# A change to a kernel

A Trainium2 kernel in raw Bass. Each change is traced through the code before it is run; then its result is given, and at the end why.

## The inputs

From the reference program:

~~~python
D_MODEL = 1024
BATCH = 1
SEQ = 512
DEPTH = 2
CHUNK = 64
N_META = 16
META_PAD = CHUNK - N_META
N_A_LAYERS = DEPTH // 2
N_B_LAYERS = DEPTH - N_A_LAYERS
ROPE_THETA = 10000.0
NORM_EPS = 1e-6
NEG_INF = -1e30
RET_HEADS = 4
RET_QK_DIM = D_MODEL // RET_HEADS
RET_V_DIM = 2 * RET_QK_DIM
RET_QK_WIDTH = RET_HEADS * RET_QK_DIM
RET_VAL_WIDTH = RET_HEADS * RET_V_DIM
RET_IN_WIDTH = 2 * RET_QK_WIDTH + 2 * RET_VAL_WIDTH
SWA_HEAD_DIM = 64
SWA_Q_HEADS = D_MODEL // SWA_HEAD_DIM
SWA_KV_HEADS = 4
SWA_GROUP = SWA_Q_HEADS // SWA_KV_HEADS
SWA_WINDOW = 128
WINDOW_CHUNKS = SWA_WINDOW // CHUNK
KV_WIDTH = SWA_KV_HEADS * SWA_HEAD_DIM
N_GROUPS = 4
EXPERTS_PER_GROUP = 4
N_EXPERTS = N_GROUPS * EXPERTS_PER_GROUP
EXPERT_FF = 256
TOP_K_INNER = 2
kernel_name = "yoco_retention_swa_sink_hier_moe"
_drawn_inputs = setup_inputs
def setup_inputs(seed: int = 0) -> dict:
    key = jax.random.key(seed)
    ks = jax.random.split(key, 24)
    f32 = jnp.float32
    def nrm(k, shape, fan_in):
        return jax.random.normal(k, shape, f32) * (fan_in ** -0.5)
    def gain(k, shape):
        return 1.0 + 0.02 * jax.random.normal(k, shape, f32)
    return {
        "x": jax.random.normal(ks[0], (BATCH, SEQ, D_MODEL), f32),
        "meta_tokens": jax.random.normal(ks[1], (N_META, D_MODEL), f32),
        "ret_norm": gain(ks[2], (N_A_LAYERS, D_MODEL)),
        "ret_w_in": nrm(ks[3], (N_A_LAYERS, D_MODEL, RET_IN_WIDTH), D_MODEL),
        "ret_w_out": nrm(ks[4], (N_A_LAYERS, RET_VAL_WIDTH, D_MODEL), RET_VAL_WIDTH),
        "kv_norm": gain(ks[5], (D_MODEL,)),
        "kv_w": nrm(ks[6], (D_MODEL, 2 * KV_WIDTH), D_MODEL),
        "kv_b": 0.02 * jax.random.normal(ks[7], (2 * KV_WIDTH,), f32),
        "swa_norm": gain(ks[8], (N_B_LAYERS, D_MODEL)),
        "swa_w_q": nrm(ks[9], (N_B_LAYERS, D_MODEL, SWA_Q_HEADS * SWA_HEAD_DIM), D_MODEL),
        "swa_b_q": 0.02 * jax.random.normal(ks[10], (N_B_LAYERS, SWA_Q_HEADS * SWA_HEAD_DIM), f32),
        "swa_sinks": 0.5 * jax.random.normal(ks[11], (N_B_LAYERS, SWA_Q_HEADS), f32),
        "swa_w_o": nrm(ks[12], (N_B_LAYERS, SWA_Q_HEADS * SWA_HEAD_DIM, D_MODEL), SWA_Q_HEADS * SWA_HEAD_DIM),
        "swa_b_o": 0.02 * jax.random.normal(ks[13], (N_B_LAYERS, D_MODEL), f32),
        "moe_norm": gain(ks[14], (DEPTH, D_MODEL)),
        "moe_w_group": nrm(ks[15], (DEPTH, D_MODEL, N_GROUPS), D_MODEL),
        "moe_w_router": nrm(ks[16], (DEPTH, D_MODEL, N_EXPERTS), D_MODEL),
        "moe_w_gate": nrm(ks[17], (DEPTH, N_EXPERTS, D_MODEL, EXPERT_FF), D_MODEL),
        "moe_w_up": nrm(ks[18], (DEPTH, N_EXPERTS, D_MODEL, EXPERT_FF), D_MODEL),
        "moe_w_down": nrm(ks[19], (DEPTH, N_EXPERTS, EXPERT_FF, D_MODEL), EXPERT_FF),
        "final_norm": gain(ks[20], (D_MODEL,)),
    }
def setup_inputs(seed=0):
    import zlib
    import numpy as np
    out = dict(_drawn_inputs(seed))
    spreads = {}
    factors = {'kv_norm': 6.954,
     'swa_norm': 7.414,
     'swa_b_q': 5.684,
     'swa_sinks': 8.0,
     'final_norm': 8.7,
     'kv_b': 3.83,
     'swa_b_o': 8.0}
    for name, (base, spread) in spreads.items():
        noise = np.random.default_rng([zlib.crc32(name.encode()), seed]).standard_normal(out[name].shape)
        drawn = base * np.exp(spread * noise) if base else spread * noise
        out[name] = __import__('jax').numpy.asarray(drawn.astype(out[name].dtype))
    for name, factor in factors.items():
        out[name] = (out[name] * factor).astype(out[name].dtype)
    return out
~~~

## The kernel

This version passes the check below. Parts that the changes do not touch are left out, as marked.

~~~python
import numpy as np
from contextlib import ExitStack
import concourse.bass as bass
from concourse import mybir
D = 1024
KT = D // 128
SEQ, N_META, CHUNK = 512, 16, 64
POS = N_META + SEQ
NT = SEQ // 128
META = NT
HALF = POS // 2
HEADS, QK, VD = 4, 256, 512
KV_HEADS, HD = 4, 64
# ... lines 14 to 17 left out
BLK = 128
# ... lines 19 to 71 left out
class Fills:
    def __init__(self, full, free):
        self.full, self.free = full, free
        self.total = [0] * 8
        self.at = {}
# ... lines 77 to 85 left out
    def bank(self, name):
        return self.at[name][0]
    def wait_free(self, eng, name, i=0):
        b, n, per = self.at[name]
        if n or not isinstance(i, int):
            eng.wait_ge(self.free[b], i * per + n)
    def wait_full(self, eng, name, i=0):
        b, n, per = self.at[name]
        eng.wait_ge(self.full[b], i * per + (n + 1))
    def wait_read(self, eng, name, i=0):
        b, n, per = self.at[name]
        eng.wait_ge(self.free[b], i * per + (n + 1))
class Steps:
    def __init__(self, eng, sem):
        self.eng, self.sem, self.n, self.i, self.per, self.off = eng, sem, 0, None, 0, 0
# ... lines 101 to 107 left out
    def done(self, ins):
        ins.then_inc(self.sem, 1)
# ... lines 110 to 113 left out
    def wait(self):
        self.eng.wait_ge(self.sem, self.count())
# ... lines 116 to 118 left out
def build(nc, a, out):
    F, I, R = mybir.dt.float32, mybir.dt.int32, mybir.dt.float32r
# ... lines 121 to 123 left out
    with ctx:
        def sem(name):
            return ctx.enter_context(nc.semaphore(name))
        def sb(name, shape, dt=F):
            return ctx.enter_context(nc.sbuf_tensor(name, shape, dt))
        def col0(t):
            return 0 if t == META else N_META + 128 * t
# ... lines 131 to 133 left out
        ident, ones, mean512, tri = (con[:, c:c + 128] for c in (C_ID, C_ONE, C_512, C_TRI))
# ... lines 135 to 141 left out
        ps = ctx.enter_context(nc.psum_tensor("ps", [128, 8, 512], F))
# ... lines 143 to 146 left out
        with ExitStack() as first:
            ring, xT, arena = (first.enter_context(nc.sbuf_tensor(n, shape, F)) for n, shape in shared)
# ... lines 149 to 167 left out
        cv = Carve()
        ret_xn = cv(5, D)
        cv.at = 0
# ... lines 171 to 178 left out
        assert VALUES - ROPE == (KT + 2) * POS
        v_tm = cv(5, VD)
        s_meta, s_t = cv(POS), cv(NT, 512)
        gate = cv(4, POS)
        o_fm, sq = cv(4, POS), cv(4, POS)
        o_pairs = s_t.rearrange("p a b -> p (a b)")[:, 0:2 * POS].rearrange("p (a b) -> p a b", a=2)
# ... lines 185 to 187 left out
        ret_junk = s_t.rearrange("p a b -> p (a b)")[:, 0:D]
# ... lines 189 to 195 left out
        cv = Carve()
        down = cv(RING, 2, D)
        xg = cv(RING, D)
        xgT = cv(RING, KT, 128)
        yo = cv(RING, D)
        moe_junk = [arena[:, VALUES + KT * 512:VALUES + KT * 512 + D], arena[:, cv.at:cv.at + D]]
        cv.at = 5 * D + KT * POS
        gat = cv(5, 2, D)
        next_junk = arena[:, cv.at:cv.at + D]
        th, hid1, hid = cv(RING, FF), cv(FF), cv(RING, FF)
        hidT = cv(2, 128)
        lg = cv(5, 20)
        small = cv(2200)
        xn = cv(5, D)
# ... lines 210 to 225 stand in the diff
        fo = cv(NT, D)
        fin_g = cv(D)
        slot_rows = nc.dram_tensor("slot_rows", (SLOTS, D), F).ap()
        slot_out = nc.dram_tensor("slot_out", (SLOTS, D), F).ap()
        full = [sem(f"bank_full{b}") for b in range(8)]
        free = [sem(f"bank_free{b}") for b in range(8)]
        fl = Fills(full, free)
        w_in = [sem(f"weights_in{s}") for s in range(RING)]
        x_in = [sem(f"x_in_{t}") for t in range(5)]
        piece_in = [[sem(f"w_piece_in{n}_{m}") for m in range(4)] for n in range(2)]
        hi_made, lo_made, x_hi_made, x_lo_made, y_hi_made, y_split = (sem(n) for n in (
            "w_hi_made", "w_lo_made", "x_hi_made", "x_lo_made", "y_hi_made", "y_split"))
        o_summed, sq_summed = sem("outputs_summed"), sem("squares_summed")
        s_const, s_zero, s_zeroed, s_rt, s_gains = (sem(n) for n in (
            "const_in", "zero_made", "slots_zeroed", "ret_tables_in", "gains_in"))
        TILES5 = [META, 0, 1, 2, 3]
        MOE_TILES = [[0, 1, 2, 3, META], [0, 1, 2, 3]]
        A, B, C, E = 0, 2, 4, 6
        def norm_plan(tag, tiles):
            fl.phase([(f"{tag}{t}", 2 * (n % 4)) for n, t in enumerate(tiles)])
        norm_plan("n0_", TILES5)
        def head_plan(z, rounds):
            names = ("Q1", "Q2", "K1", "K2", "MU", "V01", "V23", "V4", "SM", "S01", "S23", "VAR",
                     "G0", "G1", "G2", "G3", "O0", "O1", "O2", "O3")
            fl.phase([(x + z, (A, B, C, E)[n % 4]) for n, x in enumerate(names)
# ... lines 251 to 257 left out
        def moe_plan(l):
            norm_plan(f"m{l}_", MOE_TILES[l])
# ... lines 260 to 266 left out
        moe_plan(0)
        norm_plan("n1_", TILES5)
        t_norm1 = list(fl.total)
        fl.phase([(f"KV{t}", n) for n, t in enumerate(TILES5)])
        fl.phase([("Qa0", 6), ("Qb0", 7)])
        fl.phase([(f"KT{t}", (5, 0, 1, 2, 3)[n]) for n, t in enumerate(TILES5)])
        t_kv = list(fl.total)
        plan = [("QT0", 0)]
        for t in range(NT):
# ... lines 276 to 285 stand in the diff
        def all_read(eng, totals):
            for b in range(8):
                if totals[b]:
                    eng.wait_ge(free[b], totals[b])
        def pair(b):
            return ps[:, b:b + 2, 0:HALF]
        def halves(ap):
            return ap.rearrange("p (g c) -> p g c", g=2)
        def sigs(names, tag):
            return {n: sem(f"{n}{tag}") for n in names.split()}
        nrm = {k: sigs("sq_done var_done rstd_done xn_done", k) for k in ("_r", "_m0", "_s", "_m1", "_f")}
        q_ready, k_ready, gt_done, squared, y_ready, wo_used = (sem(n) for n in (
            "q_ready", "k_ready", "gate_tanh_done", "squared", "y_ready", "w_out_used"))
        mo = [sigs("eg_in eg_out d_in d_out mask_ready eb_ready slot_ready scattered "
                   "tanh_done y_out0 y_out1 y_out2 x_in0 x_in1 x_in2 down_in0 down_in1 down_in2 "
# ... lines 301 to 308 stand in the diff
        dsem_m = [sem(f"dve_steps_moe{l}") for l in range(2)]
        N_M = [0, NBLK[0] + 4]
        N_KV = NBLK[0]
        N_Q, N_O = N_KV + 1, N_KV + 3
        def w_at(n):
            return ring[:, n % RING].rearrange("p (k c) -> p k c", k=KT)
        def w_wait(eng, n, i=0):
            eng.wait_ge(w_in[n % RING], i * 16 + 16 * (n // RING + 1))
        QK_, V_C, G_ = 0, 1, 2
# ... lines 318 to 323 left out
        def piece_arrived(eng, z, i, c, m):
            if c == V_C:
                eng.wait_ge(piece_in[1][m], i * 16 + 32 if z == "r" else 16 * head_of(z, i) + 16)
            else:
                late = 16 if c == G_ else 0
                eng.wait_ge(piece_in[0][m], i * 32 + (48 + late) if z == "r" else 32 * head_of(z, i) + 16 + late)
        def out_piece_arrived(eng, n, m):
            eng.wait_ge(piece_in[1 - n % 2][m], 16 * ((HEADS if n % 2 == 0 else 2 * HEADS) + n // 2 + 1))
        def out_chunk_used(eng, n):
            if n % 2:
                fl.wait_full(eng, f"W{n // 2}_4")
            else:
                eng.wait_ge(wo_used, n // 2 + 1)
        def flat(ap):
            return ap.rearrange("p a b -> p (a b)")
        def view(at, *shape):
            v = small[:, at:at + int(np.prod(shape))]
# ... lines 341 to 343 left out
            return v.rearrange(f"p ({' '.join(names)}) -> p {' '.join(names)}", **dict(zip(names[1:], shape[1:])))
# ... lines 345 to 348 left out
        (_, OV, T1, TOP, EQ, OHG, EG, G44, SEL, M1, M2, OH1, OH2, DX, MA, MB, W1, W2, PRE, C5, NB, Z16, INCL, EB, EBS,
# ... lines 350 to 358 left out
        def block_full(eng, l, b, k, i=0):
            eng.wait_ge(full[b], block_count(l, b, k, i))
        def block_read(eng, l, b, k, i=0):
            eng.wait_ge(free[b], block_count(l, b, k, i))
        def stage(k, i, unit=16):
            return i * unit + unit * (k // RING + 1)
        def block_index(k, i):
            return slice(k, k + 1) if isinstance(i, int) else bass.ds(i * RING + k, 1)
        def outputs_read(eng, n):
            for m in range(4):
                b, at, _ = fl.at[f"O{m}a"]
                per = fl.at[f"O{m}r"][2]
# ... lines 371 to 376 stand in the diff
        def _(sp):
            def chunk(n, src):
                sp.dma_start(ring[:, n % RING], src).then_inc(w_in[n % RING], 16)
            for t in range(NT):
                sp.dma_start(h[:, t, :], a["x"][0, 128 * t:128 * t + 128, :]).then_inc(x_in[t], 16)
            def piece(slot, m, src):
                sp.dma_start(w_raw[slot][:, m].rearrange("p k c -> p (k c)"), src).then_inc(piece_in[slot][m], 16)
            for slot, c in ((0, QK_), (1, V_C)):
                for m in range(4):
                    piece(slot, m, a["w_ret"][0, c, m])
            def head(z, i):
                w = a["w_ret"][1:HEADS]
                for m, last in enumerate(("Q1", "Q2", "K1", "K2")):
# ... lines 390 to 396 left out
                for m in range(4):
                    fl.wait_full(sp, f"G{m}{z}", i)
# ... lines 399 to 408 left out
            def first_weights(l, readers):
# ... lines 410 to 412 left out
                for k in range(RING):
                    sp.dma_start(flat(down[:, k]), a["w_down"][l, k]).then_inc(mo[l][f"down_in{k}"], 16)
# ... lines 415 to 449 left out
            for dst, src in ((stab, a["t_swa"]), (sink_b, a["swa_sinks"][0].partition_broadcast(128)),
# ... lines 451 to 453 left out
                sp.dma_start(dst, src).then_inc(s_swat, 16)
# ... lines 455 to 458 left out
            sp.dma_start(flat(wo_b), a["w_o"][1]).then_inc(wo_b_in, 16)
            first_weights(1, ((0, lambda: fl.wait_full(sp, f"Qa{NT - 1}")), (1, lambda: fl.wait_full(sp, f"Qb{NT - 1}")),
                              (2, lambda: fl.wait_full(sp, f"WO{NT - 1}"))))
# ... lines 462 to 468 left out
            sp.wait_ge(s_out, 16 * NT)
        @block.tensor
        def _(pe):
            mm = nc.tensor.matmul
            def transposed(tag, tiles, src, sig):
                for n, t in enumerate(tiles):
# ... lines 475 to 480 left out
                    last.then_inc(full[b], 1)
# ... lines 482 to 489 left out
            def feature_major_product(name, i, m):
# ... lines 491 to 497 left out
                last.then_inc(full[b], 1)
            def columns(bank, r):
                return ps[0:r, bank, :].rearrange("p (m c) -> p m c", m=4)
            def head_mean(name, total, i):
# ... lines 502 to 505 left out
                last.then_inc(full[b], 1)
            def head(z, i):
# ... lines 508 to 514 left out
                for name, tiles in (("V01", (0, 1)), ("V23", (2, 3)), ("V4", (META,))):
# ... lines 516 to 522 left out
                    last.then_inc(full[b], 1)
                hd = head_of(z, i)
                pe.wait_ge(q_ready, hd * 2 + 2)
                pe.wait_ge(k_ready, hd * 2 + 2)
# ... lines 527 to 532 left out
                last.then_inc(full[b], 1)
                for name, tiles in (("S01", (0, 1)), ("S23", (2, 3))):
# ... lines 535 to 540 left out
                    last.then_inc(full[b], 1)
                if z != "a":
                    pe.wait_ge(sq_summed, hd)
# ... lines 544 to 549 left out
                for m in range(4):
# ... lines 551 to 561 left out
                    last.then_inc(full[b], 1)
# ... lines 563 to 568 left out
            for hf in range(2):
                groups = [(f"W{hf}_01", (0, 1)), (f"W{hf}_23", (2, 3)), (f"W{hf}_4", (META,))]
                for c in range(2):
# ... lines 572 to 574 left out
                    for name, tiles in groups:
# ... lines 576 to 578 left out
                        for g, t in enumerate(tiles):
                            at = slice(col0(t), col0(t) + rows(t))
# ... lines 581 to 585 left out
                        if c == 1:
                            last.then_inc(full[b], 1)
# ... lines 588 to 592 left out
            def experts(l):
                m, tiles = mo[l], MOE_TILES[l]
                transposed(f"m{l}_", tiles, xn, nrm[f"_m{l}"])
                for n, t in enumerate(tiles):
                    fl.wait_read(pe, f"m{l}_{t}")
# ... lines 598 to 602 left out
                last.then_inc(full[0], 1)
# ... lines 604 to 606 left out
                mm(ps[:, 2, 128:128 + n], ones, masks(l)[:, 0:n], start=True, stop=True).then_inc(full[2], 1)
                all_read(pe, t_blocks[l])
                def rows_to_features(k, i):
# ... lines 610 to 615 left out
                    last.then_inc(full[B_ROWS], 1)
                def gate_up(k, i):
# ... lines 618 to 625 left out
                    last.then_inc(full[b], 1)
                def hidden_to_features(k, i):
# ... lines 628 to 631 left out
                    last.then_inc(full[B_HID], 1)
                def down_project(k, i):
                    pe.wait_ge(m[f"down_in{k % RING}"], stage(k, i))
                    block_read(pe, l, B_HID, k, i)
                    for half, b in enumerate((B_YA, B_YB)):
# ... lines 637 to 641 left out
                        last.then_inc(full[b], 1)
# ... lines 643 to 666 left out
            for t in TILES5:
                b = fl.bank(f"KV{t}")
                fl.wait_free(pe, f"KV{t}")
                for k in range(KT):
                    last = mm(ps[0:rows(t), b, :], xTk[:, k, col0(t):col0(t) + rows(t)], w_at(N_KV)[:, k, :],
                              start=(k == 0), stop=(k == KT - 1))
                last.then_inc(full[b], 1)
            def project_q(t):
                for c, name in enumerate((f"Qa{t}", f"Qb{t}")):
                    b = fl.bank(name)
                    w_wait(pe, N_Q + c)
                    fl.wait_free(pe, name)
                    for k in range(KT):
                        last = mm(ps[:, b, :], xT[:, k, col0(t):col0(t) + 128], w_at(N_Q + c)[:, k, :],
                                  start=(k == 0), stop=(k == KT - 1))
                    last.then_inc(full[b], 1)
            project_q(0)
            for n, t in enumerate(TILES5):
                b, r = fl.bank(f"KT{t}"), rows(t)
                fl.wait_free(pe, f"KT{t}")
                pe.wait_ge(kr_ready, n + 1)
                for j in range(KV_HEADS):
                    last = nc.tensor.transpose(ps[:, b, 128 * j:128 * j + r], kr[0:r, n % 2, j, :], ident[0:r, 0:r])
                last.then_inc(full[b], 1)
            all_read(pe, t_kv)
            def transpose_q(t):
                fl.wait_free(pe, f"QT{t}")
                pe.wait_ge(q_rot, t + 1)
                for k in range(KT):
                    last = nc.tensor.transpose(ps[:, k // 4, 128 * (k % 4):128 * (k % 4) + 128],
                                               qr[:, 128 * k:128 * k + 128], ident)
                last.then_inc(full[0], 1)
# ... lines 699 to 756 stand in the diff
                    for k in range(KT):
                        last = mm(ps[:, 4 + c, :], oT1[:, k, :], w[:, k, :],
                                  start=(k == 0), stop=(k == KT - 1))
                last.then_inc(full[4], 1)
            all_read(pe, t_swa)
            experts(1)
        @block.scalar
        def _(act):
            def squares(tiles, sig, junk, ready):
                for n, t in enumerate(tiles):
# ... lines 767 to 772 left out
            act.dma_start(h[0:N_META, META, :], a["meta_tokens"]).then_inc(x_in[META], 16)
            act.dma_start(con[:, :], a["t_con"]).then_inc(s_const, 16)
            act.dma_start(flat(gains[:, :, :]), a["gains"]).then_inc(s_gains, 16)
            act.dma_start(wr[:, :, :, :].rearrange("p a b c -> p (a b c)"), a["w_route"]).then_inc(s_gains, 16)
            act.dma_start(arena[:, ROPE:ROPE + NRT], a["t_ret"]).then_inc(s_rt, 16)
            squares(TILES5, nrm["_r"], ret_junk, lambda t: act.wait_ge(x_in[t], 16))
            def hi_part(slot, to, m):
                nc.scalar.activation(w_hi[to][:, m], w_raw[slot][:, m], ACT.Copy).then_inc(hi_made, 1)
            for n, t in enumerate(TILES5):
                fl.wait_read(act, f"n0_{t}")
                c = slice(col0(t), col0(t) + rows(t))
                nc.scalar.activation(x_hi[:, :, c], xT[:, :, c], ACT.Copy).then_inc(x_hi_made, 1)
# ... lines 785 to 789 left out
            def square_outputs(z, i):
                fl.wait_read(act, "MU" + z, i)
                nc.scalar.activation(flat(sq), flat(o_fm), ACT.Square).then_inc(squared, 1)
            def deviation(z, i):
                b = fl.bank("VAR" + z)
                fl.wait_full(act, "VAR" + z, i)
                nc.scalar.activation(halves(rs), pair(b), ACT.Sqrt, bias=con[:, C_EPS:C_EPS + 1]).then_inc(free[b], 1)
            def head(z, i):
                def copy_outputs(m):
                    b = fl.bank(f"O{m}{z}")
                    fl.wait_full(act, f"O{m}{z}", i)
                    nc.scalar.activation(halves(o_fm[:, m, :]), pair(b), ACT.Copy).then_inc(free[b], 1)
                def clear_slots(j):
                    n = MAXBLK // (2 * HEADS)
                    dst = slot_rows.rearrange("(h j b p) c -> h j p b c", j=2, b=n, p=BLK)
                    dst = dst[1:][bass.ds(i, 1), j].rearrange("a p b c -> p (a b) c") if z == "r" else dst[head_of(z, i), j]
                    act.dma_start(dst, zero.unsqueeze(1).to_broadcast([128, n, D])).then_inc(s_zeroed, 16)
# ... lines 807 to 812 left out
                for name, t, n in (("V01", 0, 2), ("V23", 2, 2)):
                    b = fl.bank(name + z)
                    fl.wait_full(act, name + z, i)
                    nc.scalar.activation(v_tm[:, t:t + n, :], ps[:, b:b + 2, :], ACT.Copy).then_inc(free[b], 1)
# ... lines 817 to 819 left out
                nc.scalar.activation(v_tm[0:N_META, META, :], ps[0:N_META, b, :], ACT.Copy).then_inc(free[b], 1)
# ... lines 821 to 827 left out
                for m in range(4):
                    fl.wait_full(act, f"G{m}{z}", i)
# ... lines 830 to 859 left out
            def experts(l, ready):
# ... lines 861 to 873 left out
                def hidden_of(k, i):
                    block_full(act, l, B_HID, k, i)
                    nc.scalar.activation(flat(hidT), ps[:, B_HID, 0:FF], ACT.Copy).then_inc(free[B_HID], 1)
                def results_of(k, i):
# ... lines 878 to 880 left out
                    nc.scalar.activation(yo[:, j, 0:512], ps[:, B_YA, :], ACT.Copy).then_inc(free[B_YA], 1)
# ... lines 882 to 897 left out
                    block_step(k, 0)
                hidden_of(NBLK[l] - 1, 0)
                results_of(NBLK[l] - 1, 0)
            def after_retention(t):
                for hf in range(2):
                    fl.wait_read(act, f"W{hf}_4" if t == META else f"W{hf}_{'01' if t < 2 else '23'}")
            experts(0, after_retention)
            squares(TILES5, nrm["_s"], next_junk, lambda t: act.wait_ge(mo[0]["gath_used"], TILES5.index(t) + 1))
# ... lines 906 to 914 stand in the diff
            q_out(0)
            for t in range(NT):
                for g in range(2):
                    act.wait_ge(m_ready, 2 * t + g + 1)
                    for hd in range(8 * g, 8 * g + 8):
# ... lines 920 to 933 stand in the diff
        def _(dve):
            V_ = nc.vector
            def low_x(n, t):
                c = slice(col0(t), col0(t) + rows(t))
                dve.wait_ge(x_hi_made, n + 1)
                V_.tensor_tensor(x_lo[:, :, c], xT[:, :, c], x_hi[:, :, c], ALU.subtract).then_inc(x_lo_made, 1)
            def norm_tile(sig, n, t, dst):
                r = rows(t)
                dve.wait_ge(sig["rstd_done"], n + 1)
                V_.tensor_scalar(dst[0:r, t, :], h[0:r, t, :], rstd[0:r, t:t + 1], None, ALU.mult)\
                    .then_inc(sig["xn_done"], 1)
            def gained(dst, b, g, gain, c0, r):
                src = ps[:, b + g, :].rearrange("p (k c) -> p k c", k=4)[:, :, 0:r]
                return V_.tensor_tensor(dst[:, 4 * g:4 * g + 4, c0:c0 + r], src,
                                        gains[:, gain, 4 * g:4 * g + 4].unsqueeze(2).to_broadcast([128, 4, r]), ALU.mult)
            def feature_major(tag, t, gain):
                b = fl.bank(f"{tag}{t}")
                fl.wait_full(dve, f"{tag}{t}")
                gained(xT, b, 0, gain, col0(t), rows(t))
                gained(xT, b, 1, gain, col0(t), rows(t)).then_inc(free[b], 1)
            V_.memset(zero, 0.0).then_inc(s_zero, 1)
            for n, t in enumerate(TILES5):
# ... lines 956 to 968 left out
            def sum_outputs(hd, pairs):
                outputs_read(dve, hd)
                step(V_.tensor_tensor(pairs, o_fm[:, 0:2, :], o_fm[:, 2:4, :], ALU.add))
                V_.tensor_tensor(pairs[:, 0, :], pairs[:, 0, :], pairs[:, 1, :], ALU.add).then_inc(o_summed, 1)
            def sum_squares(z, i):
                dve.wait_ge(squared, i + 1 if z == "r" else {"s": HEADS - 1, "t": HEADS}[z])
                step(V_.tensor_tensor(sq[:, 0:2, :], sq[:, 0:2, :], sq[:, 2:4, :], ALU.add))
                V_.tensor_tensor(sq_sum, sq[:, 0, :], sq[:, 1, :], ALU.add).then_inc(sq_summed, 1)
            def center(z, i):
# ... lines 978 to 981 left out
                last.then_inc(free[b], 1)
            def gated(z, i):
# ... lines 984 to 989 left out
                dst = yT[:, bass.ds(i * 4, 4), :] if z == "r" else yT[:, 4 * before[z]:4 * before[z] + 4, :]
                V_.scalar_tensor_tensor(dst, o_fm, 0.5, gate, ALU.mult, ALU.mult).then_inc(y_ready, 1)
                dve.wait_ge(y_ready, i + 1 if z == "r" else before[z] + 1)
            def head(z, i):
                hd = head_of(z, i)
                if z != "a":
                    sum_outputs(i if z == "r" else HEADS - 2, o_pairs)
                for lo, hi, dst, sig in (("Q1", "Q2", qT, q_ready), ("K1", "K2", kT, k_ready)):
# ... lines 998 to 1002 left out
                    V_.tensor_tensor(halves(tmp[2]), pair(bh), halves(rope_c), ALU.mult).then_inc(free[bh], 1)
                    V_.tensor_tensor(halves(tmp[3]), pair(bl), halves(rope_s), ALU.mult).then_inc(free[bl], 1)
                    step.wait()
                    V_.tensor_tensor(dst[:, 0, :], tmp[0], tmp[1], ALU.subtract).then_inc(sig, 1)
                    fl.wait_read(dve, hi + z, i)
                    fl.wait_read(dve, lo + z, i)
                    V_.tensor_tensor(dst[:, 1, :], tmp[2], tmp[3], ALU.add).then_inc(sig, 1)
                    dve.wait_ge(sig, hd * 2 + 2)
# ... lines 1011 to 1016 left out
                V_.tensor_tensor(halves(s_meta[0:N_META, :]), pair(b)[0:N_META], halves(dec[0:N_META, :]),
                                 ALU.mult).then_inc(free[b], 1)
                for name, tiles in (("S01", (0, 1)), ("S23", (2, 3))):
# ... lines 1020 to 1024 left out
                    last.then_inc(free[b], 1)
                if z != "a":
                    gated(z, i)
                for m in range(4):
                    b = fl.bank(f"G{m}{z}")
                    dve.wait_ge(gt_done, hd * 4 + (m + 1))
                    V_.scalar_tensor_tensor(halves(gate[:, m, :]), halves(gate[:, m, :]), 1.0, pair(b),
                                            ALU.add, ALU.mult).then_inc(free[b], 1)
# ... lines 1033 to 1038 left out
            def split_y(hd):
# ... lines 1040 to 1042 left out
                dve.wait_ge(y_hi_made, hd + 1)
# ... lines 1044 to 1056 left out
            for hf in range(2):
                for name, t, n in ((f"W{hf}_01", 0, 2), (f"W{hf}_23", 2, 2)):
                    b = fl.bank(name)
                    fl.wait_full(dve, name)
                    hh = h[:, t:t + n, 512 * hf:512 * hf + 512]
                    V_.tensor_tensor(hh, ps[:, b:b + 2, :], hh, ALU.add).then_inc(free[b], 1)
# ... lines 1063 to 1067 left out
                hh = h[0:N_META, META, 512 * hf:512 * hf + 512]
                V_.tensor_tensor(hh, ps[0:N_META, b, :], hh, ALU.add).then_inc(free[b], 1)
            def experts(l):
# ... lines 1071 to 1082 left out
                V_.tensor_copy(flat(lg[:, 0:NT, :]), ps[:, 0, 0:20 * NT]).then_inc(free[0], 1)
# ... lines 1084 to 1143 left out
                V_.tensor_tensor(sl, ps[:, 2, 0:16 * nt].rearrange("p (t e) -> p t e", e=16), before[:, 0:nt, :],
                                 ALU.add).then_inc(free[2], 1)
# ... lines 1146 to 1161 left out
                def widen(k, i):
# ... lines 1163 to 1165 left out
                    last.then_inc(free[B_ROWS], 1)
                def hidden(k, i):
# ... lines 1168 to 1170 left out
                    V_.scalar_tensor_tensor(hid[:, j, :], hid1, 0.5, ps[:, b, FF:2 * FF], ALU.mult, ALU.mult)\
                        .then_inc(free[b], 1)
                def results_of(k, i):
# ... lines 1174 to 1176 left out
                    V_.tensor_copy(yo[:, j, 512:1024], ps[:, B_YB, :]).then_inc(free[B_YB], 1)
# ... lines 1178 to 1196 left out
                def combine(t):
# ... lines 1198 to 1201 left out
                    V_.scalar_tensor_tensor(h[0:r, t, :], gat[0:r, t, 1, :], v(W2, nt)[0:r, t:t + 1],
                                            h[0:r, t, :], ALU.mult, ALU.add).then_inc(m["gath_used"], 1)
# ... lines 1204 to 1206 left out
            def kv_features(t):
# ... lines 1208 to 1214 left out
                last.then_inc(free[b], 1)
# ... lines 1216 to 1233 left out
            def rotate_sum(A_, B_, outs):
                step.wait()
                for o in outs:
                    last = V_.tensor_tensor(o, A_.rearrange("p (h c) -> p h c", c=64),
                                            B_.rearrange("p (h c) -> p h c", c=64), ALU.add)
                return last
            for n, t in enumerate(TILES5):
                b, r = fl.bank(f"KV{t}"), rows(t)
# ... lines 1242 to 1244 left out
                V_.tensor_tensor(kvs[0:r, n % 2, :], ps[0:r, b, :], kvb[0:r, :], ALU.add).then_inc(free[b], 1)
# ... lines 1246 to 1250 left out
                rotate_parts(kvs[0:r, n % 2, 0:256], t, r, 4, flat(kA)[0:r], flat(kB)[0:r])
                rotate_sum(flat(kA)[0:r], flat(kB)[0:r],
                           [kr[0:r, n % 2, :, 0:64], kr[0:r, n % 2, :, 64:128]]).then_inc(kr_ready, 1)
            def biased_q(t):
                for c, name in enumerate((f"Qa{t}", f"Qb{t}")):
                    fl.wait_full(dve, name)
                    if c == 0 and t:
                        fl.wait_full(dve, f"QT{t - 1}")
                        dve.wait_ge(q_rot, t)
                    b = fl.bank(name)
                    V_.tensor_tensor(qs[:, 512 * c:512 * c + 512], ps[:, b, :], qb[:, 512 * c:512 * c + 512],
                                     ALU.add).then_inc(free[b], 1)
            def rotate_q(t):
                fl.wait_read(dve, f"Qa{t}")
                fl.wait_read(dve, f"Qb{t}")
                rotate_parts(qs, t, 128, 16, qA, qr)
            def rotated_q(t):
                rotate_sum(qA, qr, [qr.rearrange("p (h c) -> p h c", c=64)]).then_inc(q_rot, 1)
# ... lines 1269 to 1274 stand in the diff
                        b = fl.bank(f"S{t}_{p}")
                        fl.wait_full(dve, f"S{t}_{p}")
                        h0 = head_pair(p)[0]
                        V_.scalar_tensor_tensor(P[:, h0:h0 + 3:2, :], ps[:, b, :].rearrange("p (h k) -> p h k", h=2),
                                                HD ** -0.5, mask, ALU.mult, ALU.add).then_inc(free[b], 1)
                        fl.wait_read(dve, f"S{t}_{p}")
                        step.done(V_.tensor_reduce(mx[:, h0:h0 + 3:2], P[:, h0:h0 + 3:2, :], X, ALU.max))
# ... lines 1282 to 1308 stand in the diff
                fl.wait_full(dve, f"WO{t}")
                dve.wait_ge(bo_added, t + 1)
                V_.tensor_tensor(h[:, t, :], flat(ps[:, 4:6, :]), h[:, t, :], ALU.add).then_inc(free[4], 1)
            combine = experts(1)
            dve.wait_ge(fin_in, 16)
            for n in range(NT + 1):
                if n < NT:
                    combine(n)
                if n:
                    t = n - 1
                    dve.wait_ge(nrm["_f"]["rstd_done"], t + 1)
                    V_.scalar_tensor_tensor(fo[:, t, :], h[:, t, :], rstd[:, t:t + 1], fin_g, ALU.mult, ALU.mult)\
                        .then_inc(fin_done, 1)
        @block.gpsimd
        def _(pool):
            G = nc.gpsimd
            def deviations(tiles, sig):
                for n, t in enumerate(tiles):
                    r = rows(t)
                    pool.wait_ge(sig["sq_done"], n + 1)
                    G.tensor_scalar(var[0:r, t:t + 1], ss[0:r, t:t + 1], 1.0 / D, EPS, ALU.mult, ALU.add)\
                        .then_inc(sig["var_done"], 1)
                    pool.wait_ge(sig["var_done"], n + 1)
                    G.tensor_tensor(rstd[0:r, t:t + 1], var[0:r, t:t + 1], con[0:r, C_NH:C_NH + 1], ALU.pow)\
# ... lines 1333 to 1335 left out
            def low_piece(slot, to, m, number):
                pool.wait_ge(hi_made, number)
                G.tensor_tensor(w_lo[slot][:, m], w_raw[slot][:, m], w_hi[to][:, m], ALU.subtract).then_inc(lo_made, 1)
# ... lines 1339 to 1349 left out
            def experts(l):
# ... lines 1351 to 1355 left out
                for t in tiles:
                    r = rows(t)
                    for c in range(2):
                        G.indirect_dma_start(slot_rows, bass.IndirectOffsetOnAxis(slot_i[0:r, c, t:t + 1], 0),
# ... lines 1360 to 1362 left out
                for t in TILES5[l:]:
                    r = rows(t)
                    for c in range(2):
                        G.indirect_dma_start(gat[0:r, t, c, :], None, slot_out,
                                             bass.IndirectOffsetOnAxis(slot_i[0:r, c, t:t + 1], 0))\
                            .then_inc(m[f"gathered{t}"], 16)
            experts(0)
            deviations(TILES5, nrm["_s"])
            pool.wait_ge(s_swat, 80)
            for t in range(NT):
# ... lines 1373 to 1378 stand in the diff
                G.tensor_copy(V[0:r, t, :], kvs[0:r, n % 2, 256:512]).then_inc(V_ready, 1)
            pool.wait_ge(VX_zero, 1)
            pool.wait_ge(V_ready, 5)
            for t in range(NT):
                G.tensor_copy(VX[0:N_META, t, :], V[0:N_META, META, :]).then_inc(VX_ready, 1)
                if t:
                    G.tensor_copy(VX[64:128, t, :], V[64:128, t - 1, :]).then_inc(VX_ready, 1)
            experts(1)
            deviations(MOE_TILES[1], nrm["_f"])
_NAMES = ["x", "meta_tokens", "kv_b", "swa_b_q", "swa_sinks", "swa_b_o", "final_norm"]
def _chunks(w):
    kk, nn = w.shape[0] // D, w.shape[1] // 512
    w = w.reshape(kk, KT, 128, nn, 512).transpose(3, 0, 2, 1, 4)
    return np.ascontiguousarray(w.reshape(nn * kk, 128, KT * 512))
def _pieces(w):
    return np.ascontiguousarray(w.reshape(KT, 128, 4, 128).transpose(2, 1, 0, 3)).reshape(4, 128, KT * 128)
def _layout(i):
    out = {n: np.ascontiguousarray(i[n]) for n in _NAMES}
    w = i["ret_w_in"][0]
    heads = []
    for hd in range(HEADS):
        qk = np.concatenate([w[:, QK * hd:QK * hd + QK], w[:, D + QK * hd:D + QK * hd + QK]], axis=1)
        vg = [w[:, 2 * D + n * HEADS * VD + VD * hd:2 * D + n * HEADS * VD + VD * hd + VD] for n in range(2)]
        heads.append(np.stack([_pieces(x) for x in (qk, *vg)]))
    out["w_ret"] = np.stack(heads)
# ... lines 1404 to 1410 stand in the diff
    dn = i["moe_w_down"].reshape(2, EXPERTS, 2, 128, D).transpose(0, 1, 3, 2, 4)
    out["w_down"] = np.ascontiguousarray(dn).reshape(2, EXPERTS, 128, 2 * D)
    route = np.concatenate([i["moe_w_group"], i["moe_w_router"]], axis=2)
    out["w_route"] = np.ascontiguousarray(route.reshape(2, KT, 128, 20).transpose(2, 0, 1, 3)).reshape(128, -1)
    g = np.stack([i["ret_norm"][0], i["kv_norm"], i["swa_norm"][0], i["moe_norm"][0], i["moe_norm"][1]])
    out["gains"] = np.ascontiguousarray(g.reshape(5, KT, 128).transpose(2, 0, 1)).reshape(128, -1)
    return out
def kernel(**inputs):
# ... lines 1419 to 1425 left out
    out = nc.dram_tensor("out", (1, SEQ, D), mybir.dt.float32, kind="ExternalOutput").ap()
    build(nc, aps, out)
    return _run(nc, [{f"in_{n}": v for n, v in arrays.items()}], core_ids=[0]).results[0]["out"]
~~~

## The check

Each version is built for the chip and then run in the instruction-level simulator with its race detector on. The run must end, and the outputs must be finite and agree with the reference within bounds. A version can fail by a data race, a semaphore race, a deadlock, NaN or inf, wrong values, a read of memory that it has not written, or a refusal by the build. The simulator fills memory that was never written with NaN and refuses most reads of bytes that still belong to an earlier tile.

## Change 1, to the kernel above

~~~diff
--- before.py
+++ after.py
@@ -210,16 +210,16 @@
         cv = Carve()
         xn1 = cv(5, D)
         xTk = cv(KT, POS)
-        kT2 = cv(4, POS)
+        kX = cv(KV_HEADS, NT, 256)
+        PT = arena[:, cv.at:cv.at + 4 * 512].rearrange("p (n q) -> p n q", n=4)
         kr, kA, kB = cv(2, 4, 128), cv(4, 64), cv(4, 64)
         kvs = cv(2, 512)
         V, VX = cv(5, 256), cv(NT, 256)
-        qs, qA, qr, oN = cv(D), cv(D), cv(D), cv(D)
+        qs, qA, qr = cv(D), cv(D), cv(D)
         qT1, oT1 = cv(KT, 128), cv(KT, 128)
         stab = cv(NST)
         sink_b, mx, nmx, es, sx, sm, rc = (cv(16) for _ in range(7))
         kvb, qb, bo = cv(512), cv(D), cv(D)
-        PT = cv(2, 4, 128)
         P = arena[:, 0:16 * 256].rearrange("p (h k) -> p h k", h=16)
         wo_b = arena[:, 5 * D:5 * D + KT * 512].rearrange("p (k n) -> p k n", k=KT)
         cv = Carve()
@@ -276,10 +276,10 @@
             plan += [(f"S{t}_{p}", p % 6) for p in range(8)]
             if t + 1 < NT:
                 plan += [(f"Qa{t + 1}", 4), (f"Qb{t + 1}", 5)]
-            plan += [(f"AV{t}", 6)] + [(f"PT{t}_{p}", p % 4) for p in range(8)]
+            plan += [(f"AV{t}_0", 6), (f"AV{t}_1", 7)] + [(f"PT{t}_{n}", n % 4) for n in range(8)]
             if t + 1 < NT:
                 plan += [(f"QT{t + 1}", 0)]
-            plan += [(f"OT{t}", 2), (f"WO{t}", 4)]
+            plan += [(f"WO{t}", 4)]
         fl.phase(plan)
         t_swa = list(fl.total)
         moe_plan(1)
@@ -301,8 +301,8 @@
                    "gathered0 gathered1 gathered2 gathered3 gathered4 gath_used", f"_{l}") for l in range(2)]
         s_swat, kr_ready, V_ready, VX_zero, VX_ready = (sem(n) for n in (
             "swa_tables_in", "k_rotated", "V_ready", "VX_zeroed", "VX_ready"))
-        q_rot, m_ready, p_exp, snk_exp, bo_added = (sem(n) for n in (
-            "q_rotated", "max_ready", "p_exp", "sink_exp", "bo_added"))
+        q_rot, m_ready, p_exp, snk_exp, p_scaled, av_used, k_padded, bo_added = (sem(n) for n in (
+            "q_rotated", "max_ready", "p_exp", "sink_exp", "p_scaled", "weighed_parts", "k_padded", "bo_added"))
         wo_b_in = sem("w_o_b_in")
         fin_done, s_out, fin_in = sem("final_done"), sem("out_stored"), sem("final_gain_in")
         dsem = {k: sem(f"dve_steps_{k}") for k in ("retention", "attention")}
@@ -371,6 +371,11 @@
                 eng.wait_ge(free[b], n * per + (at + 1))
         def head_pair(p):
             return (4 * (p // 2) + p % 2, 4 * (p // 2) + p % 2 + 2)
+        def part_buffer_free(eng, t, n):
+            if t or n >= 4:
+                eng.wait_ge(av_used, 4 * t + n // 2 - 1)
+        def part_of(n):
+            return 2 * (n // 4) + n % 2, n % 4 // 2
         def masks(l):
             return view(0, EXPERTS * 5)
         @block.sync
@@ -699,58 +704,56 @@
             transpose_q(0)
             for t in range(NT):
                 fl.wait_read(pe, f"QT{t}")
-                ranges = ((0, 0, CHUNK), (CHUNK, col0(t) - CHUNK, CHUNK + 128)) if t else \
-                    ((0, 0, CHUNK), (CHUNK, 0, CHUNK), (2 * CHUNK, col0(t), 128))
-                for p in range(8):
-                    b = fl.bank(f"S{t}_{p}")
-                    fl.wait_free(pe, f"S{t}_{p}")
-                    for g, hd in enumerate(head_pair(p)):
-                        o = 64 * (hd % 2)
-                        q = qT1[o:o + 64, hd // 2, :]
-                        for at, c, n in ranges:
-                            last = mm(ps[:, b, 256 * g + at:256 * g + at + n], q,
-                                      kT2[o:o + 64, hd // 4, c:c + n], start=True, stop=True)
-                    last.then_inc(full[b], 1)
+                for j in range(KV_HEADS):
+                    for p in (2 * j, 2 * j + 1):
+                        fl.wait_free(pe, f"S{t}_{p}")
+                    for g in range(2):
+                        for p in (2 * j, 2 * j + 1):
+                            b, hd = fl.bank(f"S{t}_{p}"), head_pair(p)[g]
+                            o = 64 * (hd % 2)
+                            last = mm(ps[:, b, 256 * g:256 * g + 256], qT1[o:o + 64, hd // 2, :],
+                                      kX[o:o + 64, j, t, :], start=True, stop=True)
+                            if g == 1:
+                                last.then_inc(full[b], 1)
                 if t + 1 < NT:
                     project_q(t + 1)
-                fl.wait_free(pe, f"AV{t}")
-                def weigh(p):
-                    fl.wait_read(pe, f"PT{t}_{p}")
-                    for g in range(2):
-                        hd = 2 * p + g
-                        dst = ps[:, 6 + hd // 8, 64 * (hd % 8):64 * (hd % 8) + 64]
-                        j = 64 * (hd // 4)
-                        mm(dst, PT[:, p % 2, 2 * g, :], VX[:, t, j:j + 64], start=True, stop=False)
-                        last = mm(dst, PT[:, p % 2, 2 * g + 1, :], V[:, t, j:j + 64], start=False, stop=True)
-                    if p == 7:
-                        last.then_inc(full[6], 1)
+                def transpose_part(n):
+                    j, c = part_of(n)
+                    b = fl.bank(f"PT{t}_{n}")
+                    fl.wait_free(pe, f"PT{t}_{n}")
+                    pe.wait_ge(p_scaled, 4 * t + j + 1)
+                    for hh in range(4):
+                        last = nc.tensor.transpose(ps[:, b, 128 * hh:128 * hh + 128],
+                                                   P[:, 4 * j + hh, 128 * c:128 * c + 128], ident)
+                    last.then_inc(full[b], 1)
+                def weigh(pair_):
+                    b = fl.bank(f"AV{t}_{pair_}")
+                    fl.wait_free(pe, f"AV{t}_{pair_}")
+                    for c in range(2):
+                        for g in range(2):
+                            fl.wait_read(pe, f"PT{t}_{4 * pair_ + 2 * c + g}")
+                        for g in range(2):
+                            j = 2 * pair_ + g
+                            w = V if c else VX
+                            last = mm(ps[64 * g:64 * g + 64, b, :], w[:, t, 64 * j:64 * j + 64],
+                                      PT[:, 2 * c + g, :], start=(c == 0), stop=(c == 1))
+                        last.then_inc(av_used, 1)
                 if t == 0:
                     pe.wait_ge(V_ready, 5)
                     pe.wait_ge(VX_ready, 2 * NT - 1)
-                for p in range(8):
-                    b = fl.bank(f"PT{t}_{p}")
-                    fl.wait_free(pe, f"PT{t}_{p}")
-                    pe.wait_ge(p_exp, 16 * t + 2 * p + 2)
-                    for g in range(2):
-                        for c in range(2):
-                            last = nc.tensor.transpose(ps[:, b, 128 * (2 * g + c):128 * (2 * g + c) + 128],
-                                                       P[:, 2 * p + g, 128 * c:128 * c + 128], ident)
-                    last.then_inc(full[b], 1)
-                    if p:
-                        weigh(p - 1)
-                weigh(7)
+                for n in range(6):
+                    transpose_part(n)
+                weigh(0)
+                for n in range(6, 8):
+                    transpose_part(n)
+                weigh(1)
                 if t + 1 < NT:
                     transpose_q(t + 1)
-                fl.wait_free(pe, f"OT{t}")
-                fl.wait_read(pe, f"AV{t}")
-                for k in range(KT):
-                    last = nc.tensor.transpose(ps[:, 2 + k // 4, 128 * (k % 4):128 * (k % 4) + 128],
-                                               oN[:, 128 * k:128 * k + 128], ident)
-                last.then_inc(full[2], 1)
                 fl.wait_free(pe, f"WO{t}")
                 if t + 1 < NT:
                     fl.wait_read(pe, f"Qb{t + 1}")
-                fl.wait_read(pe, f"OT{t}")
+                for n in range(2):
+                    fl.wait_read(pe, f"AV{t}_{n}")
                 w_wait(pe, N_O)
                 pe.wait_ge(wo_b_in, 16)
                 for c, w in enumerate((w_at(N_O), wo_b)):
@@ -906,9 +909,16 @@
             for n, t in enumerate(TILES5):
                 b, r = fl.bank(f"KT{t}"), rows(t)
                 fl.wait_full(act, f"KT{t}")
-                nc.scalar.activation(kT2[:, :, col0(t):col0(t) + r],
-                                     ps[:, b, :].rearrange("p (j c) -> p j c", j=4)[:, :, 0:r], ACT.Copy)\
-                    .then_inc(free[b], 1)
+                src = ps[:, b, :].rearrange("p (j c) -> p j c", j=4)
+                if t == META:
+                    act.wait_ge(k_padded, 1)
+                    for tt in range(NT):
+                        last = nc.scalar.activation(kX[:, :, tt, 0:N_META], src[:, :, 0:r], ACT.Copy)
+                else:
+                    last = nc.scalar.activation(kX[:, :, t, 128:256], src, ACT.Copy)
+                    if t + 1 < NT:
+                        last = nc.scalar.activation(kX[:, :, t + 1, 64:128], src[:, :, 64:128], ACT.Copy)
+                last.then_inc(free[b], 1)
             def q_out(t):
                 fl.wait_full(act, f"QT{t}")
                 nc.scalar.activation(flat(qT1), flat(ps[:, 0:2, :]), ACT.Copy).then_inc(free[0], 1)
@@ -920,14 +930,19 @@
                         nc.scalar.activation(P[:, hd, :], P[:, hd, :], ACT.Exp, bias=nmx[:, hd:hd + 1],
                                              accum_out=sm[:, hd:hd + 1]).then_inc(p_exp, 1)
                     nc.scalar.activation(sx[:, 8 * g:8 * g + 8], es[:, 8 * g:8 * g + 8], ACT.Exp).then_inc(snk_exp, 1)
-                for p in range(1, 8, 2):
-                    b = fl.bank(f"PT{t}_{p}")
-                    fl.wait_full(act, f"PT{t}_{p}")
-                    nc.scalar.activation(flat(PT[:, 1]), ps[:, b, :], ACT.Copy).then_inc(free[b], 1)
+                for n in range(1, 8, 2):
+                    b = fl.bank(f"PT{t}_{n}")
+                    fl.wait_full(act, f"PT{t}_{n}")
+                    part_buffer_free(act, t, n)
+                    nc.scalar.activation(PT[:, n % 4, :], ps[:, b, :], ACT.Copy).then_inc(free[b], 1)
                 if t + 1 < NT:
                     q_out(t + 1)
-                fl.wait_full(act, f"OT{t}")
-                nc.scalar.activation(flat(oT1), flat(ps[:, 2:4, :]), ACT.Copy).then_inc(free[2], 1)
+                for n in range(2):
+                    b = fl.bank(f"AV{t}_{n}")
+                    act.wait_ge(av_used, 4 * t + 2 * n + 2)
+                    if n == 0 and t:
+                        fl.wait_full(act, f"WO{t - 1}")
+                    nc.scalar.activation(flat(oT1[:, 4 * n:4 * n + 4, :]), ps[:, b, :], ACT.Copy).then_inc(free[b], 1)
             experts(1, lambda t: fl.wait_read(act, f"WO{t}"))
             squares(MOE_TILES[1], nrm["_f"], next_junk, lambda t: act.wait_ge(mo[1]["gath_used"], t + 1))
         @block.vector
@@ -1269,6 +1284,9 @@
             for part in (biased_q, rotate_q, rotated_q):
                 part(0)
             for t in range(NT):
+                if t:
+                    for n in range(8):
+                        fl.wait_full(dve, f"PT{t - 1}_{n}")
                 mask = stab[:, 480 + 256 * min(t, 1):480 + 256 * min(t, 1) + 256].unsqueeze(1).to_broadcast([128, 2, 256])
                 for g in range(2):
                     for p in range(4 * g, 4 * g + 4):
@@ -1282,27 +1300,29 @@
                     step.wait()
                     c = slice(8 * g, 8 * g + 8)
                     step(V_.tensor_tensor(mx[:, c], mx[:, c], sink_b[:, c], ALU.max))
-                    if t:
-                        dve.wait_ge(p_exp, 16 * t)
-                        dve.wait_ge(snk_exp, 2 * t)
                     step(V_.tensor_tensor(es[:, c], sink_b[:, c], mx[:, c], ALU.subtract))
                     V_.tensor_scalar(nmx[:, c], mx[:, c], -1.0, None, ALU.mult).then_inc(m_ready, 1)
-                for p, part in zip(range(0, 8, 2), (biased_q, rotate_q, rotated_q, None)):
-                    b = fl.bank(f"PT{t}_{p}")
-                    fl.wait_full(dve, f"PT{t}_{p}")
-                    V_.tensor_copy(flat(PT[:, 0]), ps[:, b, :]).then_inc(free[b], 1)
+                def scale_heads(g):
+                    dve.wait_ge(snk_exp, 2 * t + g + 1)
+                    dve.wait_ge(p_exp, 16 * t + 8 * g + 8)
+                    c = slice(8 * g, 8 * g + 8)
+                    step(V_.tensor_tensor(rc[:, c], sm[:, c], sx[:, c], ALU.add))
+                    step(V_.reciprocal(rc[:, c], rc[:, c]))
+                    for j in (2 * g, 2 * g + 1):
+                        hs = slice(4 * j, 4 * j + 4)
+                        V_.tensor_tensor(P[:, hs, :], P[:, hs, :], rc[:, hs].unsqueeze(2).to_broadcast([128, 4, 256]),
+                                         ALU.mult).then_inc(p_scaled, 1)
+                def copy_part(n):
+                    b = fl.bank(f"PT{t}_{n}")
+                    fl.wait_full(dve, f"PT{t}_{n}")
+                    part_buffer_free(dve, t, n)
+                    V_.tensor_copy(PT[:, n % 4, :], ps[:, b, :]).then_inc(free[b], 1)
+                scale_heads(0)
+                scale_heads(1)
+                for n, part in zip(range(0, 8, 2), (biased_q, rotate_q, rotated_q, None)):
+                    copy_part(n)
                     if t + 1 < NT and part:
                         part(t + 1)
-                dve.wait_ge(snk_exp, 2 * t + 2)
-                dve.wait_ge(p_exp, 16 * t + 16)
-                step(V_.tensor_tensor(rc, sm, sx, ALU.add))
-                step(V_.reciprocal(rc, rc))
-                fl.wait_full(dve, f"AV{t}")
-                if t:
-                    fl.wait_full(dve, f"OT{t - 1}")
-                V_.tensor_tensor(oN.rearrange("p (h c) -> p h c", c=64),
-                                 flat(ps[:, 6:8, :]).rearrange("p (h c) -> p h c", c=64),
-                                 rc.unsqueeze(2).to_broadcast([128, 16, 64]), ALU.mult).then_inc(free[6], 1)
                 if t == NT - 1:
                     for n in range(t):
                         norm_tile(nrm["_m1"], n, n, xn)
@@ -1373,6 +1393,7 @@
                 pool.wait_ge(nrm["_s"]["xn_done"], t + 2)
                 G.tensor_tensor(h[:, t, :], h[:, t, :], bo, ALU.add).then_inc(bo_added, 1)
             G.memset(flat(VX), 0.0).then_inc(VX_zero, 1)
+            G.memset(kX[:, :, :, 0:128], 0.0).then_inc(k_padded, 1)
             for n, t in enumerate(TILES5):
                 r = rows(t)
                 fl.wait_read(pool, f"KV{t}")
@@ -1404,7 +1425,8 @@
     w = i["ret_w_out"][0]
     out["w_ret_out"] = np.stack([_pieces(w[D * c:D * c + D, 512 * hf:512 * hf + 512])
                                  for hf in range(2) for c in range(2)])
-    out["w_kv"], out["w_q"], out["w_o"] = _chunks(i["kv_w"]), _chunks(i["swa_w_q"][0]), _chunks(i["swa_w_o"][0])
+    w_o = i["swa_w_o"][0].reshape(2, 2, 4, HD, D).transpose(0, 2, 1, 3, 4).reshape(D, D)
+    out["w_kv"], out["w_q"], out["w_o"] = _chunks(i["kv_w"]), _chunks(i["swa_w_q"][0]), _chunks(w_o)
     gu = np.concatenate([i["moe_w_gate"], i["moe_w_up"]], axis=3)
     out["w_gu"] = np.ascontiguousarray(gu.reshape(2, EXPERTS, KT, 128, 512).transpose(0, 1, 3, 2, 4)).reshape(
         2, EXPERTS, 128, KT * 512)
~~~

### Trace

1. The diff, hunk by hunk.
- Arena: `kT2` becomes `kX = cv(KV_HEADS, NT, 256)`; `PT` becomes a four-buffer alias starting where `kr` starts; `oN` and the old `PT` go.
- Plan: `AV{t}` becomes `AV{t}_0` in bank 6 and `AV{t}_1` in bank 7; `PT{t}_{n}` stays on `n % 4`; `OT{t}` goes.
- Semaphores `p_scaled`, `av_used`, `k_padded` are added, with helpers `part_buffer_free` and `part_of`.
- Tensor queue: scores from `kX`; P is scaled before its transposes; `weigh(pair_)` produces feature-major outputs; output transposes are removed.
- Scalar queue: fills `kX`, copies odd parts, copies AV into `oT1`.
- Vector queue: waits for the old P, runs `scale_heads` and `copy_part`, drops the `oN` write.
- Pool queue: clears `kX[:, :, :, 0:128]`.
- Host: `w_o` rows are permuted.

2. Arena, in fp32 elements. `xn1` ends at 5120 and `xTk` at 9344. `kX` takes 4096 and ends at 13440. `PT` covers 13440..15488, over `kr` (1024), `kA` and `kB` (512) and `kvs[0]` (512). Growth is 4096 - 2112 - 1024 - 1024 = -64, so space is not at stake.
Can a part copy hit live `kr` or `kvs`? The tensor queue waits `pe.wait_ge(V_ready, 5)` before the first part transpose, and its `kr` transposes come earlier in its own queue. Copies wait on `full` of a part. The alias closes there.

3. `kX` contents. Scalar takes META first: `act.wait_ge(k_padded, 1)`, then columns 0:16 of all four tiles. Tile 0 writes 128:256 of slot 0 and 64:128 of slot 1; tile 3 writes only its own 128:256. Columns 16:64, and 64:128 of slot 0, stay zero from the memset. `VX` has the same layout: META in rows 0:16, the previous tile in 64:128.
Does the memset race with layer 0's `gat`, which starts at 9344? Pool first waits `xn_done` up to 5, which follows squares that wait `gath_used` for each tile. That orders it.

4. Scores. For j=0, p is 0 and 1, heads (0,2) and (1,3). Operands start at partitions 0 and 64. The two row tiles alternate between banks 0 and 1, and each bank sees only one row tile, so the PSUM page's row-tile collision does not arise. At j=2 the waits for S4 and S5 both precede the matmuls; S4's wait covers WO{t-1}, which also occupied bank 5. At j=3, S6 and S7 reuse banks 0 and 1 after waiting for S0 and S1 to be read.

5. Softmax scaling. `scale_heads(g)` waits `snk_exp >= 2t+g+1` and `p_exp >= 16t+8g+8` before touching those heads. These waits also cover the ones removed ahead of `es` and `nmx` in the next trip. Part j is transposed after `p_scaled >= 4t+j+1`. For the next trip, Vector waits `full` of all eight PT names before overwriting P. Order holds.

6. Part buffers. Each trip adds four to `av_used`: pair 0 c 0, pair 0 c 1, pair 1 c 0, pair 1 c 1. For t=1: n=0 asks 3, n=2 asks 4, n=4 asks 5, n=6 asks 6. The prior readers of those buffers are trip 0's third and fourth increments and trip 1's first and second. Exact.
Does the tensor queue block itself? Transposes 0..5 need only PT0 and PT1 read for banks 0 and 1; `weigh(0)` needs parts 0..3 read; part 4's copy then sees 4t+1. No cycle arises here.

7. `weigh` operands. lhsT is [128, 64], rhs is [128, 512], and the output is partitions 64g..64g+63 of one bank. The two accumulation groups in that bank are in different quadrants, which the PSUM page calls independent, so `start=(c == 0)` for each is sound. Result partition 64g+d, column block hh of pair n is head 4(2n+g)+hh. `transpose(0, 2, 1, 3, 4)` orders weight rows as pair, hh, g, d. These agree.

8. `oT1`: Scalar waits `av_used >= 4t+2n+2`, and for n=0 and t>0 `full` of WO{t-1}, then increments `free[6]` or `free[7]`. WO waits `wait_read` of both AV names. The transposed Q uses bank 1 after PT5 was read, through `weigh(1)`.

9. Counts of `full` on banks 6 and 7. `Fills` keeps one index n per name, used for both sides: `wait_full` asks `full[b] >= n + 1` and `wait_read` asks `free[b] >= n + 1`. The old AV ended with `last.then_inc(full[6], 1)`. The new `weigh` has only `last.then_inc(av_used, 1)`. Is `full[6]` raised for AV anywhere else? The tensor queue's attention loop is printed whole, and its `full` increments there are for S, Qa/Qb, PT, QT and WO (`full[4]`); none is for bank 6 or 7.
So the plan counts four AV fills in each bank while `full[6]` and `full[7]` get none.

10. Does a later wait use that count? `moe_plan(1)` calls `norm_plan("m1_", [0, 1, 2, 3])` with banks `2 * (n % 4)`: 0, 2, 4, 6. Name `m1_3` lies in bank 6, with n equal to all earlier planned fills, the four AVs included. Inside the attention loop nothing waits on `full[6]`, since Scalar uses `av_used`; the loop therefore runs through, and `all_read(pe, t_swa)` passes because `free` was raised.
In `experts(1)` the tensor queue transposes tile 3 into bank 6 and does `last.then_inc(full[b], 1)`. With N fills of bank 6 planned before attention, `full[6]` becomes N+1, while `wait_full` for `m1_3` asks N+5.

11. Could the missing four arrive later? `feature_major` does `fl.wait_full(dve, f"{tag}{t}")` and only afterwards increments `free[b]`. Its call for layer 1 is in lines left out, but the tensor queue's `fl.wait_read(pe, f"m1_{t}")` needs that `free[6]` increment before routing and every later expert matmul. Vector waits for `full[6]`, and the tensor queue waits for Vector. Nothing else raises `full[6]`. `Fills.phase` is also left out, but `wait_free` and `wait_read` on the never-cleared semaphores show that n is cumulative.

12. Remaining overlays. Layer 1's square scratch at 15360 (with RING 3, as `down_in0..2` shows) covers `kvs[1]` and part of V; Scalar reaches it after `av_used >= 16`, when all V reads are done. Early `xn` writes at t=3 cover `stab` and the small vectors after Vector's last use of them. The waits before the table DMAs are left out and carry no weight here.

13. Weighing: buffers, operands and layout hold wherever the lines are printed. The certain fault, on any schedule, is the four `full[6]` increments lost with the old AV. The forecast is that attention finishes and the second expert layer's fourth norm tile never gets past its wait: a deadlock.

Verdict before the run: it deadlocks (chance of passing: 4 in 100).

### Result

The version deadlocked.

~~~text
DeadlockException: Deadlock detected!
simulate(): machine quiescent with 57 timeline(s) still parked — deadlock:
  core 0 I-4409: parked on SemWait { wait: SyncWait { sync_type: semaphore, id: 114, ant_name: Some("bank_free6"), wait_mode: sem_ge_imm, wait_value: Some(53), wait_reg: None }, receive_overhead_ns: 29 }
  core 0 I-514: parked on SemWait { wait: SyncWait { sync_type: semaphore, id: 202, ant_name: Some("scattered_1"), wait_mode: sem_ge_imm, wait_value: Some(128), wait_reg: None }, receive_overhead_ns: 0 }
  core 0 I-5345: parked on SemWait { wait: SyncWait { sync_type: semaphore, id: 195, ant_name: Some("eg_in_1"), wait_mode: sem_ge_imm, wait_value: Some(1), wait_reg: None }, receive_overhead_ns: 8 }
[cut]
~~~

## Trying a fix

Steps 9 to 11 found this fault. The park on `bank_free6` for 53 fits step 11's `fl.wait_read(pe, f"m1_{t}")` at tile 3; `scattered_1` and `eg_in_1` are layer 1 waits likely downstream. The message is cut. Each AV fill must raise its bank's `full`, on 6 and 7 alike.

~~~diff
--- before.py
+++ after.py
@@ -374,5 +374,8 @@
         def part_buffer_free(eng, t, n):
             if t or n >= 4:
-                eng.wait_ge(av_used, 4 * t + n // 2 - 1)
+                if n % 4 < 2:
+                    eng.wait_ge(av_used, 2 * t + n // 4)
+                else:
+                    fl.wait_full(eng, f"AV{t}_0" if n >= 4 else f"AV{t - 1}_1")
         def part_of(n):
             return 2 * (n // 4) + n % 2, n % 4 // 2
@@ -738,5 +741,5 @@
                             last = mm(ps[64 * g:64 * g + 64, b, :], w[:, t, 64 * j:64 * j + 64],
                                       PT[:, 2 * c + g, :], start=(c == 0), stop=(c == 1))
-                        last.then_inc(av_used, 1)
+                        last.then_inc(full[b] if c else av_used, 1)
                 if t == 0:
                     pe.wait_ge(V_ready, 5)
@@ -940,5 +943,5 @@
                 for n in range(2):
                     b = fl.bank(f"AV{t}_{n}")
-                    act.wait_ge(av_used, 4 * t + 2 * n + 2)
+                    fl.wait_full(act, f"AV{t}_{n}")
                     if n == 0 and t:
                         fl.wait_full(act, f"WO{t - 1}")
~~~

Each AV fill now raises `full` of its bank once, as planned, so `m1_3` finds its count. The other half of each pair raises `av_used`, twice a trip: parts 0, 1 ask 2t and parts 4, 5 ask 2t+1, while buffers 2 and 3 wait for the preceding AV fill. Copies and transposes form no new cycle. The remaining risk is an overlay or a left-out wait in the second expert layer, which the deadlock hid. Chance of passing: 82 in 100.

The patched version passed the check.

The run confirms that the patched version ends and agrees with the reference; it was not run on a chip. It does not test the bank 7 half or the split of `av_used` alone. The patch cures the fault: `full[6]` and `full[7]` each rise once per AV fill. The added waits order nothing more, since each replaces a count of the same matmuls, and the change keeps all its parts. That the other two parked waits follow from the first rests on left-out lines.

## Why change 1 failed

The rule is the code's own: `wait_full` and `wait_read` ask the same `n + 1`, so every planned fill must raise its bank's `full` once as well as its `free` wherever a later wait asks for that bank's count. Before the change, `last.then_inc(full[6], 1)` at the end of `weigh` kept the two counts level. Attention itself finished because Scalar waited there on `av_used`. A chip would hang too, since the code issues four increments of `full[6]` too few; not run.

The trace in hindsight. Steps 9 to 11 decided it.

Step 6 is incomplete in "need only PT0 and PT1 read": that covers the bank waits of parts 4 and 5. Parts 0 to 3 need the scores in their banks read, and every part also waits `p_scaled`, as step 5 has it; the no-cycle finding stands.

Step 12 is incomplete in "covers `kvs[1]` and part of V": the scratch 15360..16384 also covers the last 128 elements of `PT`, 15360..15488. Its closing `av_used >= 16` covers those reads too; in the patched version Scalar's wait for the last AV fill takes its place.

Step 11 rested on the left-out body of `phase` for the cumulative count; the deadlock and the pass after the repair fit that. The patched version keeps the layouts of steps 2 to 5 and 7, and its run found no fault in them.

To carry over. When a change signals a planned bank fill through a new semaphore, recount that bank's `full` increments against the planned fills, and follow the cumulative count to the bank's next user in a later phase.
